# A change to a kernel

A Trainium2 kernel in Tile. Each change is traced through the code before it is run; then its result is given, and at the end why.

## The inputs

From the reference program:

~~~python
D_MODEL = 1024
BATCH = 1
SEQ = 256
DEPTH = 2
GRID_W = 64
CTX_LEN = 256
EPS = 1e-6
NEG_INF = -1e30
N_MOD = 6
D_FF = 4 * D_MODEL
ROPE_BASE = 10000.0
HY_WIDTH = D_MODEL // 2
HY_SHORT = 3
HY_EMB = 33
HY_BANDS = (HY_EMB - 1) // 2
HY_HIDDEN = 64
HY_TARGET = 1e-2
HY_FAST_PCT = 0.3
HY_SLOW_PCT = 1.5
HY_MIN_DECAY = -math.log(HY_TARGET) / HY_SLOW_PCT
HY_MAX_DECAY = -math.log(HY_TARGET) / HY_FAST_PCT
ATT_HEADS = 8
ATT_KV_HEADS = 2
ATT_GROUP = ATT_HEADS // ATT_KV_HEADS
HEAD_DIM = 64
ATT_WIDTH = ATT_HEADS * HEAD_DIM
KV_WIDTH = ATT_KV_HEADS * HEAD_DIM
WINDOW = 128
BLOCK = 128
EV_IN = 3 * HY_WIDTH + ATT_WIDTH + 2 * KV_WIDTH
EV_OUT = HY_WIDTH + ATT_WIDTH
RET_HEADS = 4
RET_DK = D_MODEL // RET_HEADS
RET_DV = 2 * RET_DK
RET_CHUNK = 128
RET_QK = RET_HEADS * RET_DK
RET_V = RET_HEADS * RET_DV
OD_IN = 2 * RET_QK + 3 * RET_V
OD_OUT = RET_V
N_EVEN = (DEPTH + 1) // 2
N_ODD = DEPTH // 2
kernel_name = 'hybrid_hyena_swa_retention_dit'
~~~

The reference program's inputs, by name, type and shape:

~~~text
x: float32 [1, 256, 1024]
c: float32 [1, 1024]
ctx: float32 [1, 256, 1024]
c_ctx: float32 [1024]
ada_w: float32 [2, 1024, 6144]
ada_b: float32 [2, 6144]
norm_mix_g: float32 [2, 1024]
norm_mlp_g: float32 [2, 1024]
mlp_w1: float32 [2, 1024, 4096]
mlp_w2: float32 [2, 4096, 1024]
ev_w_in: float32 [1, 1024, 2304]
ev_w_out: float32 [1, 1024, 1024]
hy_conv_w: float32 [1, 3, 1536]
hy_conv_b: float32 [1, 1536]
hy_w1: float32 [1, 33, 64]
hy_b1: float32 [1, 64]
hy_w2: float32 [1, 64, 64]
hy_b2: float32 [1, 64]
hy_w3: float32 [1, 64, 1024]
hy_freq: float32 [1, 64]
hy_decay: float32 [1, 2, 512]
hy_bias: float32 [1, 512]
attn_sink: float32 [1, 8]
od_w_in: float32 [1, 1024, 8192]
od_w_out: float32 [1, 2048, 1024]
ret_log_rate: float32 [1, 2, 4]
final_g: float32 [1024]
~~~

## The kernel

This version passes the check below. Parts that the changes do not touch are left out, as marked.

~~~python
import math
from contextlib import nullcontext
import numpy as np
import concourse.bass as bass
import concourse.tile as tile
from concourse import mybir
F32 = mybir.dt.float32
F32R = mybir.dt.float32r
BF16 = mybir.dt.bfloat16
AF = mybir.ActivationFunctionType
ALU = mybir.AluOpType
AX = mybir.AxisListType
P = 128
D = 1024
KT = 8
SEQ = 256
TOK = 512
D_FF = 4096
EPS = 1e-6
GRID_W = 64
HY = 512
NFREQ = 256
NEG = -1e30
TWO_PI = 2.0 * math.pi
MAGIC = 1.5 * 2.0**23
RET_HEADS = 4
MLP1_TAGS = ((("qh", "ql"), ("kh0", "kl0")), (("kh1", "kl1"), ("vh", "vl")))
PRIO = 400
NORM_PRIO = 700
START_PRIO = 2000
T2_MLP, T2_EVEN, T2_ODD = 8, 8, 6
EVEN_MORE = 1
SINE2 = 1
W_AT = 3
SLOT0 = (2, 2, 2)
SLOTS = ((1, 1, 1, 1, 1, 1), (1, 1, 1, 1, 1, 1), (1, 1, 1, 1, 1, 1), (1, 0, 1, 0, 0, 0))
SPREAD2 = 2
SH_A, SC_A, G_A, SH_M, SC_M, G_M = range(6)
PAR = {}
_n = 0
for _name, _w in (
    ("cc", 16), ("mix_g0", 8), ("mix_g1", 8), ("mlp_g0", 8), ("mlp_g1", 8), ("fin_g", 8),
    ("ada_b0", 48), ("ada_b1", 48), ("conv_w", 36), ("conv_b", 12),
    ("sink", 8), ("rate", 8), ("hy", 3),
):
    PAR[_name] = (_n, _n + _w)
    _n += _w
N_PAR = _n
CST = {}
_n = 0
for _name, _w in (("ident", 128), ("tneg", 2), ("wf", 2)):
    CST[_name] = (_n, _n + _w)
    _n += _w
N_CST = _n
def unit_list():
    u = []
    def a(name, kts, c0):
        u.append((name, tuple(kts), tuple(range(c0, c0 + 128))))
    def b(name, cols, js=range(4)):
        for j in js:
            u.append((name, (2 * j, 2 * j + 1), tuple(cols)))
    def mlp(layer):
        def w1(g):
            if g == 0:
                b(f"w1_{layer}", range(512))
            for m in range(4 if g == 0 else 0, 8):
                a(f"w1_{layer}", range(8), g * 1024 + m * 128)
        def w2(g):
            for m in range(8):
                a(f"w2_{layer}", range(8 * g, 8 * g + 8), m * 128)
        w1(0)
        for g in range(1, 4):
            w1(g)
            w2(g - 1)
        w2(3)
    iq, ik, iv = 1536, 2048, 2176
    def qcols(t):
        return [*range(iq + 64 * t, iq + 64 * t + 64), *range(iq + 64 * (4 + t), iq + 64 * (4 + t) + 64)]
    b("ev_in", [*range(ik, ik + 128), *range(iv, iv + 128), *qcols(0), *qcols(1)])
    for t in (2, 3):
        u.append(("ev_in", tuple(range(8)), tuple(qcols(t))))
    for i in range(4):
        a("ev_in", range(8), 512 + 128 * i)
        a("ev_in", range(8), 1024 + 128 * i)
    for i in range(4):
        a("ev_in", range(8), 128 * i)
    b("ev_out", range(512), (2, 3, 0, 1))
    for m in range(4, 8):
        a("ev_out", range(8), 128 * m)
    mlp(0)
    for hd in range(RET_HEADS):
        b("od_in", [*range(256 * hd, 256 * hd + 256), *range(1024 + 256 * hd, 1024 + 256 * hd + 256)])
        if 0 < hd < 3:
            od_out_units(u, hd - 1)
        for base in (2048, 4096, 6144):
            b("od_in", range(base + 512 * hd, base + 512 * hd + 512))
    od_out_units(u, 2)
    od_out_units(u, 3)
    mlp(1)
    return u
def od_out_units(u, hd):
    for mp in range(4):
        u.append(("od_out", tuple(range(4 * hd, 4 * hd + 4)), tuple(range(256 * mp, 256 * mp + 256))))
class Build:
    def __init__(self, tc, I, out, dbg=None):
        self.tc, self.nc, self.I, self.out, self.dbg = tc, tc.nc, I, out, dbg
        nc = self.nc
        self.V, self.S, self.G, self.PE = nc.vector, nc.scalar, nc.gpsimd, nc.tensor
        self.queue = []
        self.engines = {mybir.EngineType.PE, mybir.EngineType.Activation, mybir.EngineType.DVE}
        self.n_units = len(unit_list())
        self.unit_made = 0
    def dump(self, name, ap):
        if self.dbg is not None and name in self.dbg:
            self.nc.sync.dma_start(self.dbg[name], ap)
    def mm(self, o, lhsT, rhs, start, stop):
        return self.PE.matmul(o, lhsT=lhsT, rhs=rhs, start=start, stop=stop)
    def mm3(self, o, lhs, rhs, first, last):
        (lh, ll), (rh, rl) = lhs, rhs
        self.mm(o, lh, rh, first, False)
        self.mm(o, lh, rl, False, False)
        self.last_mm = self.mm(o, ll, rh, False, last).ins
    def tt(self, o, a, b, op, eng=None):
        return (eng or self.V).tensor_tensor(o, a, b, op=op)
    def lo(self, o, x, hi, eng=None):
        return self.tt(o, x, hi.bitcast(F32), ALU.subtract, eng)
    def psm(self):
        return self.ps.tile([P, 512], F32, tag="m", name="psm", bufs=3)
    def psa(self):
        return self.ps.tile([P, 512], F32, tag="a", name="psa", bufs=3)
    def four(self):
        return [self.psm(), self.psm(), self.psm(), self.psa()]
    def psd(self):
        return self.ps.tile([P, 512], F32, tag="d", name="psd", bufs=1)
    def psn(self):
        return self.ps.tile([P, 512], F32, tag="n", name="psn", bufs=1)
    def t2(self, n=512):
        return self.tmp2.tile([P, n], F32, tag="t2", name="t2", bufs=self.n_t2)
    def nq(self):
        return self.tmp.tile([P, 512], F32, tag="nq", name="nq", bufs=4)
    def raw(self, src):
        t = self.wp.tile([P, 1024], F32, tag="raw", name="raw", bufs=5)
        self.last_dma = self.nc.sync.dma_start(t, src).ins
        return t
    def unit_raw(self):
        src = self.raw(self.I["w"][self.unit_made])
        self.unit_made += 1
        return src
    def make_unit(self, src=None):
        with self.tc.high_priority(PRIO):
            src = src or self.unit_raw()
            hi = self.wp.tile([P, 1024], F32R, tag="wh", name="wh", bufs=3)
            lo = self.wp.tile([P, 1024], F32R, tag="wl", name="wl", bufs=3)
            self.S.copy(hi, src)
            self.lo(lo, src, hi)
        return hi, lo
    def make_ahead(self):
        if self.unit_made < self.n_units:
            self.queue.append(self.make_unit())
    def unit(self, ahead=2):
        while len(self.queue) < ahead and self.unit_made < self.n_units:
            self.queue.append(self.make_unit())
        return self.queue.pop(0)
    def ada_mm(self, ps, kt, j, n, rhs):
        self.PE.matmul(
            ps[32 * j : 32 * j + 32, 0:n], lhsT=self.csil[:, kt, :], rhs=rhs,
            start=kt == 0, stop=kt == 7, tile_position=(0, 32 * j),
        )
    def ada_out(self, layer, ps, n, runs):
        sb = self.tmp.tile([P, n], F32, tag="ad", name="ad", bufs=1)
# ... lines 171 to 177 left out
        for vec, kt, nk, f in runs:
            nj = nk // nb
            m = self.mod[layer][:, vec, kt : kt + nk]
            p0 = PAR[f"ada_b{layer}"][0] + 8 * vec + kt
            bias = self.par[:, p0 : p0 + nk].rearrange("p (j b) -> p j b", b=nb).unsqueeze(3).to_broadcast([P, nj, nb, 2])
            self.tt(m.rearrange("p (j b) i -> p j b i", b=nb), src[:, f // nb : f // nb + nj, :, 0:2], bias, ALU.add)
            if vec in (SC_A, SC_M):
                g0 = PAR[("mix_g" if vec == SC_A else "mlp_g") + str(layer)][0] + kt
                g = self.par[:, g0 : g0 + nk].unsqueeze(2).to_broadcast([P, nk, 2])
                self.V.scalar_tensor_tensor(m, m, 1.0, g, op0=ALU.add, op1=ALU.mult)
    def ada_first(self, fg):
        raws = []
        for c in range(4):
            raws.append(self.raw(self.I["ada0"][fg, c]))
            if c == W_AT:
                self.first_raw = self.unit_raw()
        self.last_load = self.last_dma
        ps = self.psd() if fg % 2 == 0 else self.psa()
        for c in range(4):
            for h in range(2):
                for j in range(4):
                    self.ada_mm(ps, 2 * c + h, j, P, raws[c][:, 512 * h + P * j : 512 * h + P * j + P])
            if c < 3:
                yield 1
        for _ in self.ada_out(0, ps, P, [(SH_A, 2 * fg, 2, 0), (SC_A, 2 * fg, 2, 2)]):
            yield 1
        yield 1
    def ada(self, layer, *vecs):
        ps = self.psd()
        n = 256 * len(vecs)
        for kt in range(KT):
            raws = [self.raw(self.I["ada"][layer, v, kt]) for v in vecs]
            for j in range(4):
                c = j * n
                self.ada_mm(ps, kt, j, n, raws[c // 1024][:, c % 1024 : c % 1024 + n])
            if kt == KT - 1:
                for x in self.ada_out(layer, ps, n, [(v, 0, 8, 8 * i) for i, v in enumerate(vecs)]):
                    yield x
            yield
    def ada_v(self, layer, vec, n):
        acc = [self.tmp2.tile([P, 1024], F32, tag="ac", name="ac", bufs=2) for _ in range(n)]
        for kt in range(KT):
            src = self.raw(self.I["ada"][layer, vec, kt])
            for i, a in enumerate(acc):
                c = self.csil[:, kt, i : i + 1]
                if kt:
# ... lines 224 to 228 left out
        for j in range(4):
            for i, a in enumerate(acc):
                self.PE.matmul(
                    ps[32 * j : 32 * j + 32, 0:256], lhsT=self.sel[:, i], rhs=a[:, 256 * j : 256 * j + 256],
# ... lines 233 to 237 left out
    def more(self, n=1):
        for _ in range(n):
            while self.adas:
                try:
                    if next(self.adas[0]):
                        return
                    break
                except StopIteration:
                    self.adas.pop(0)
    def all_adas(self):
        while self.adas:
            self.more()
    def square(self, kt, g):
        sq = self.nq()
        self.S.activation(sq[:, g], self.res[:, kt, g], AF.Square)
        return sq
    def sums(self, T, n):
        acc = self.nq()
        g = slice(0, T)
        first = self.square(0, g)
        for kt in range(1, n):
            sq = self.square(kt, g)
            self.tt(acc[:, g], (first if kt == 1 else acc)[:, g], sq[:, g], ALU.add)
        return acc
    def rstd(self, acc, n, g, psr):
        rs = self.rstd_first(acc, n, g)
        self.across(rs, (g.stop - g.start) // P, psr[:, g], self.nq())
        return psr[:, g]
    def rstd_first(self, acc, n, g):
        return self.inv_sqrt(self.rstd_sums(self.rstd_parts(acc, n, g), g), (g.stop - g.start) // P, D)
    def rstd_parts(self, acc, n, g):
        for kt in range(n, KT - 1):
            sq = self.square(kt, g)
            self.tt(acc[:, g], acc[:, g], sq[:, g], ALU.add)
        return [acc] + ([self.square(KT - 1, g)] if n < KT else [])
    def rstd_sums(self, parts, g, ps=None):
        nt = (g.stop - g.start) // P
        ps = self.psa() if ps is None else ps
        for i, x in enumerate(parts):
            for t in range(nt):
                ts = slice(g.start + t * P, g.start + t * P + P)
                self.mm(ps[:, 2 * t : 2 * t + 2], x[:, ts], self.ones[:, 0:2], i == 0 and t == 0, i == len(parts) - 1 and t == nt - 1)
        return ps[:, 0 : 2 * nt].rearrange("p (t x) -> p t x", x=2)[:, :, 0]
    def across(self, rs, n, ps, dg):
        self.mm(ps, self.ones, self.diagonal(rs, n, dg), True, True)
    def diagonal(self, rs, n, dg):
        dg = dg[:, : n * P]
        self.tt(
            dg.rearrange("p (t j) -> p t j", t=n),
            self.ident.unsqueeze(1).to_broadcast([P, n, P]),
            rs.unsqueeze(2).to_broadcast([P, n, P]), ALU.mult,
        )
        return dg
    def inv_sqrt(self, x, n, count, eps=EPS):
        V = self.V
        v, r, a = (self.small.tile([P, 4], F32, tag=f"nw{i}", name="nw")[:, :n] for i in range(3))
        self.S.activation(r, x, AF.Sqrt, bias=self.eps if eps else 0.0, scale=1.0 / count)
        V.tensor_scalar(v, x, 1.0 / count, eps, op0=ALU.mult, op1=ALU.add)
        V.reciprocal(r, r)
        V.scalar_tensor_tensor(a, r, -0.5, r, op0=ALU.mult, op1=ALU.mult)
        self.tt(a, a, v, ALU.mult)
        V.scalar_tensor_tensor(r, a, 1.5, r, op0=ALU.add, op1=ALU.mult)
        return r
    def modulated(self, layer, sh, sc, psr, h, kts, g):
        mod = self.mod[layer]
        parts = []
        for kt in kts:
            t = self.nq()
            for i in range(2):
                s = slice(max(g.start, SEQ * i), min(g.stop, SEQ * i + SEQ))
                if s.start < s.stop:
                    parts.append((kt, t, s, mod[:, sc, kt, i : i + 1], mod[:, sh, kt, i : i + 1]))
        for kt, t, s, a, b in parts:
            r = psr[:, s.start - g.start : s.stop - g.start]
            self.V.scalar_tensor_tensor(t[:, s], self.res[:, kt, s], a, r, op0=ALU.mult, op1=ALU.mult)
            self.last_act = self.S.activation(h[kt][0][:, s], t[:, s], AF.Identity, bias=b).ins
        for kt, t, s, a, b in parts:
            self.last_lo = self.V.scalar_tensor_tensor(h[kt][1][:, s], t[:, s], b, h[kt][0][:, s].bitcast(F32), op0=ALU.add, op1=ALU.subtract).ins
    def norm_late(self, layer, sh, sc, h, part):
        lat = slice(0, SEQ)
        mod = self.mod[layer]
        dg = self.nq()
        self.V.memset(dg[:, SEQ : SEQ + 2], 1.0 / P)
        for i, (hi, lo) in enumerate(self.h_whole):
            x, y = (z.rearrange("p (k t) -> p k t", k=4)[:, :, SEQ:] for z in (hi, lo))
            shift = mod[:, sh, 4 * i : 4 * i + 4, :]
            self.S.copy(x, shift)
            self.lo(y, shift, x)
        with self.tc.high_priority(NORM_PRIO):
            for kt in range(KT):
                r, c = self.res[:, kt, lat], mod[:, sc, kt, 0:1]
                self.S.activation(h[kt][0][:, lat], r, AF.Copy, scale=c)
                self.V.scalar_tensor_tensor(h[kt][1][:, lat], r, c, h[kt][0][:, lat].bitcast(F32), op0=ALU.mult, op1=ALU.subtract)
        acc = self.sums(SEQ, 6)
        with self.tc.manual_schedule(engines={mybir.EngineType.PE}):
            for j in range(3):
                part(j, None, (0, 1))
            sums = self.rstd_sums(self.rstd_parts(acc, 6, lat), lat, self.psd())
            part(3, None, (0, 1))
            with self.tc.high_priority(NORM_PRIO):
                self.diagonal(self.inv_sqrt(sums, 2, D), 2, dg)
            ps = self.psn()
            self.mm(ps[:, : SEQ + 2], self.ones, dg[:, : SEQ + 2], True, True)
            self.rms = self.tmp2.tile([P, SEQ + 2], F32, tag="diff", name="rms", bufs=1)
            with self.tc.high_priority(NORM_PRIO):
                self.S.copy(self.rms, ps[:, : SEQ + 2])
    def norm_proj(self, layer, sh, sc, h, part):
        lat, ctx = slice(0, SEQ), slice(SEQ, TOK)
        acc, both, late = self.begun
        prio = lambda: self.tc.high_priority(NORM_PRIO)
        def mod(g, *kts):
            with prio():
                self.modulated(layer, sh, sc, both if g is lat else other, h, kts, g)
        with self.tc.manual_schedule(engines=self.engines):
            mod(lat, 0, 1)
            late()
            part(0, lat, (0,))
            with prio():
                sums = self.rstd_sums(self.rstd_parts(acc, 6, ctx), ctx)
            part(0, lat, (1,))
            mod(lat, 2, 3)
            with prio():
                dg = self.diagonal(self.inv_sqrt(sums, 2, D), 2, self.nq())
            self.make_ahead()
            part(1, lat, (0,))
            mod(lat, 4, 5)
            with prio():
                other = self.psa()[:, ctx]
                self.mm(other, self.ones, dg, True, True)
            part(1, lat, (1,))
            mod(ctx, 0, 1)
            part(2, lat, (0, 1))
            mod(ctx, 2, 3)
            part(0, ctx, (0, 1))
            mod(ctx, 4, 5)
            self.make_ahead()
            part(1, ctx, (0, 1))
            mod(lat, 6, 7)
            part(2, ctx, (0, 1))
            mod(ctx, 6, 7)
            self.make_ahead()
            part(3, lat, (0, 1))
            part(3, ctx, (0, 1))
    def split(self, pool, tag, src, n):
        hi = pool.tile([P, n], F32R, tag=tag, name="hi")
        lo = pool.tile([P, n], F32R, tag=tag, name="lo")
        self.S.copy(hi, src)
        self.lo(lo, src, hi)
        return hi, lo
    def add_res(self, ps, layer, vec, m, g):
        for i in range(2):
            s = slice(max(g.start, SEQ * i), min(g.stop, SEQ * i + SEQ))
            if s.start < s.stop:
                r = self.res[:, m, s]
                self.V.scalar_tensor_tensor(r, ps[:, s], self.mod[layer][:, vec, m, i : i + 1], r, op0=ALU.mult, op1=ALU.add)
    def split_part(self, h, pss):
        us = {}
        def part(j, g, xs):
            if j not in us:
                us[j] = self.unit(1)
            wh, wl = us[j]
            for x in xs:
                kt = 2 * j + x
                for m in range(4):
                    c = x * 512 + m * 128
                    g = g or slice(0, SEQ + 2)
                    self.mm3(
                        pss[m][:, g], (wh[:, c : c + 128], wl[:, c : c + 128]), (h[kt][0][:, g], h[kt][1][:, g]),
                        kt == 0 and g.start == 0, kt == 7 and (g.stop == TOK or self.T == SEQ),
                    )
        return part
    def proj_k(self, h, pss, kts, first, last, u=None, x0=0, ms=range(4)):
        wh, wl = u or self.unit()
        for x, kt in enumerate(kts):
            for m in ms:
                c = (x + x0) * 512 + m * 128
                self.mm3(pss[m], (wh[:, c : c + 128], wl[:, c : c + 128]), h[kt], first and x == 0, last and x == len(kts) - 1)
    def proj_a(self, h, T, ps=None, u=None, g=None, kts=range(8)):
        ps = self.psm() if ps is None else ps
        wh, wl = u or self.unit()
        g = g or slice(0, T)
        for kt in kts:
            c = kt * 128
            self.mm3(ps[:, g], (wh[:, c : c + 128], wl[:, c : c + 128]), (h[kt][0][:, g], h[kt][1][:, g]), kt == 0, kt == 7)
        return ps
    def tail(self, h, T, layer, vec, ms):
        lat, ctx = slice(0, SEQ), slice(SEQ, TOK)
        acc = self.sums(TOK, 6)
        us = [self.unit(1) for _ in ms]
        pss = [self.psm() for _ in ms]
        both = self.psn()[:, lat]
        prio = lambda: self.tc.high_priority(NORM_PRIO)
        with self.tc.manual_schedule(engines=self.engines):
            self.proj_a(h, T, pss[0], us[0], lat)
            with prio():
                self.add_res(pss[0], layer, vec, ms[0], lat)
            self.make_ahead()
            self.proj_a(h, T, pss[1], us[1], lat)
            with prio():
                self.add_res(pss[1], layer, vec, ms[1], lat)
            self.proj_a(h, T, pss[0], us[0], ctx, kts=range(4))
            with prio():
                rs = self.rstd_first(acc, 6, lat)
                dg = self.diagonal(rs, 2, self.nq())
            self.proj_a(h, T, pss[0], us[0], ctx, kts=range(4, 8))
            self.add_res(pss[0], layer, vec, ms[0], ctx)
            self.proj_a(h, T, pss[1], us[1], ctx, kts=range(5))
            with prio():
                self.mm(both, self.ones, dg, True, True)
            self.make_ahead()
            self.proj_a(h, T, pss[1], us[1], ctx, kts=range(5, 8))
        self.begun = acc, both, lambda: self.add_res(pss[1], layer, vec, ms[1], ctx)
    def mlp(self, layer, T, spread=0, pool=None):
        tc = self.tc
        with nullcontext(pool) if pool else tc.tile_pool(name="mlp", bufs=1, reuse_waits="tile") as pool:
            if layer == 0:
                self.tmp2, self.n_t2 = pool, T2_MLP
            TW = T if layer == 0 else T + 2
            h = self.h_tiles(pool, TW)
            self.T = T
            first = self.four()
            part = self.split_part(h, first)
            if layer == 0:
                self.norm_proj(layer, SH_M, SC_M, h, part)
            else:
                self.norm_late(layer, SH_M, SC_M, h, part)
            hid = {}
            end = self.last_mm
            def evac(g, m, ps):
                if m == 0:
                    tags = [("hh", "hl")] * 2 if layer == 0 else MLP1_TAGS[g % 2]
                    hid[g] = [[pool.tile([P, 4 * T], F32R, tag=x, name="hid", bufs=1 if layer else 4) for x in pair] for pair in tags]
                hh, hl = hid[g][m // 4]
                sl = slice((m % 4) * T, (m % 4) * T + T)
                q = self.t2()
                if layer == 0:
                    r = self.t2()
                    self.S.activation(r[:, :T], ps[:, :T], AF.Relu)
                    self.tt(q[:, :T], r[:, :T], r[:, :T], ALU.mult)
                else:
                    self.tt(q[:, :TW], ps[:, :TW], self.rms, ALU.mult)
                def rest():
                    if layer:
                        self.S.activation(q[:, :T], q[:, :T], AF.Relu, bias=q[:, T : T + 1])
                        self.S.activation(q[:, :T], q[:, :T], AF.Square)
                    self.S.copy(hh[:, sl], q[:, :T])
                    self.lo(hl[:, sl], q[:, :T], hh[:, sl])
                return rest
            def w1(g):
                m0 = 0
                if g == 0:
                    m0 = 4
                    for rest in [evac(g, m, ps) for m, ps in enumerate(first)]:
                        rest()
                for m in range(m0, 8):
                    evac(g, m, self.proj_a(h, TW, self.psa() if layer and g == 0 and m < 6 else None))()
                    with self.tc.issue_after(end), self.tc.issue_after(self.last_lo):
                        self.more(spread)
            def w2(g):
                hs = []
                for kt in range(8):
                    hh, hl = hid[g][kt // 4]
                    sl = slice((kt % 4) * T, (kt % 4) * T + T)
                    hs.append((hh[:, sl], hl[:, sl]))
                if layer and g == 3:
                    self.final(hs)
# ... lines 504 to 515 left out
    def h_tiles(self, pool, T):
        h = []
        self.h_whole = []
        for i in range(2):
            hh = pool.tile([P, 4 * T], F32R, tag=f"hx{i}", name="hx")
            hl = pool.tile([P, 4 * T], F32R, tag=f"hy{i}", name="hy")
            self.h_whole.append((hh, hl))
            h += [(hh[:, j * T : j * T + T], hl[:, j * T : j * T + T]) for j in range(4)]
        return h
    def sine(self, o, ps, n, par):
        V = self.V
        fr, b = par
        a = self.t2()[: 64, :n]
        k = self.t2()[: 64, :n]
        V.tensor_scalar(a, ps, b, fr, op0=ALU.add, op1=ALU.mult)
        yield
        V.tensor_scalar(k, a, 1.0 / TWO_PI, MAGIC, op0=ALU.mult, op1=ALU.add)
        yield
        V.tensor_scalar(k, k, MAGIC, None, op0=ALU.subtract)
        yield
        c1 = 6.28125
# ... lines 537 to 544 left out
    def filter_loads(self, pool):
        nc, I = self.nc, self.I
        self.hp = pool.tile([64, 384], F32, tag="c2", name="hyp")
        nc.sync.dma_start(self.hp, I["hyp"])
        row = pool.tile([1, 1536], F32, tag="pt", name="row")
        nc.sync.dma_start(row, I["hyrow"])
        for i in range(4):
            nc.sync.dma_start(self.res[:, 2 * i : 2 * i + 2], I["x"][:, 2 * i : 2 * i + 2])
        w3 = pool.tile([64, 1024], F32, tag="pt", name="w3")
        self.filter_in = w3, row
    def start(self, pool, h):
        tc, nc, V, S, G = self.tc, self.nc, self.V, self.S, self.G
        hp, (w3, row) = self.hp, self.filter_in
        everything = slice(0, TOK)
        engines = {mybir.EngineType.PE, mybir.EngineType.Activation, mybir.EngineType.DVE}
        b1, b2, fr = (self.par[:64, PAR["hy"][0] + i : PAR["hy"][0] + i + 1] for i in range(3))
        t0 = CST["tneg"][0]
        hid = pool.tile([64, 512], F32, tag="c2", name="hid")
        dexp = pool.tile([P, 2, 2, 512], F32, tag="zt", name="dexp")
        ht = self.ht = pool.tile([P, 2, 2, 512], F32, tag="zt", name="ht")
        def steps(g, n=99):
            for _ in range(n):
                if next(g, 0) == 0:
                    break
        with tc.manual_schedule(engines=engines):
            sq = {}
            def square(kt):
                sq[kt] = self.t2()
                S.activation(sq[kt], self.res[:, kt], AF.Square)
            def add(a, b, eng=None):
                self.tt(sq[a], sq[a], sq.pop(b), ALU.add, eng)
            def table(f):
                S.activation(self.small.tile([P, 4], F32, tag="pre", name="pre")[:, 0:1], self.eps, f)
# ... lines 578 to 587 left out
            for i in range(2):
                dec.append(self.psm())
                self.mm(dec[i], self.ones[0:1, :], row[:, 512 * i : 512 * i + 512], True, True)
            sine = self.sine(hid[:, 0:256], pm1[:64, :256], 256, (fr, b1))
# ... lines 592 to 611 left out
            table(AF.Sqrt)
            ada = self.ada_first(0)
            steps(ada, 1)
            nc.sync.dma_start(w3, self.I["w3"])
            rs = self.inv_sqrt(self.rstd_sums([sq[0]], everything), 4, D)
            def hts(t):
                psh = [self.psd() if t else self.psa(), self.psa()]
                for i in range(2):
                    self.mm(psh[i], hid[:, 256 + P * t : 384 + P * t], w3[:, 512 * i : 512 * i + 512], True, True)
                for i in range(2):
                    self.tt(ht[:, t, i], psh[i], dexp[:, t, i], ALU.mult)
            steps(ada, 3)
            psr = self.psn()
            self.across(rs, 4, psr, self.t2())
            sine = self.sine(hid[:, 256:512], pm2[:64, :256], 256, (fr, b2))
            steps(sine, SINE2)
            u = self.make_unit(self.first_raw)
            steps(ada)
            for fg in range(4):
                ks = (2 * fg, 2 * fg + 1)
                for kt in ks:
                    self.modulated(0, SH_A, SC_A, psr, h, (kt,), everything)
                if fg < 3:
                    ada = self.ada_first(fg + 1)
                    steps(ada, 2)
                if fg == 0:
                    pss = self.four()
                    steps(sine)
                pk = lambda x, ms: self.proj_k(h, pss, ks[x : x + 1], fg == 0 and x == 0, fg == 3 and x == 1, u, x, ms)
                if fg == 2:
                    steps(ada, 2)
                pk(0, range(4))
                if fg == 1:
                    hts(0)
                if fg < 3:
                    v = self.make_unit(self.first_raw)
                if fg == 2:
                    steps(ada)
                    hts(1)
                    G.memset(ht[0:1, 0, 1, :], 0.0)
                    acc = None
                    for i in range(4):
                        x = self.t2()
                        S.activation(x, ht[:, i // 2, i % 2], AF.Square)
                        if i:
                            self.last_sum = self.tt(acc, acc, x, ALU.add, self.G).ins
                        else:
                            acc = x
                    self.ht_sums = acc
                pk(1, (0, 1))
                if fg < 3:
# ... lines 663 to 668 left out
    def filter_norm(self, pool):
        nc, V, S, G = self.nc, self.V, self.S, self.G
        ht = self.ht
        rs = self.inv_sqrt(self.rstd_sums([self.ht_sums], slice(0, 512), self.psd()), 4, 1, 0.0)
        yield 1
        rn = self.nq()
        psr = self.psd()
        self.across(rs, 4, psr, self.t2())
        S.copy(rn, psr)
        yield 1
        bias = self.nq()
        ps = self.psd()
        self.mm(ps, self.ones[0:1, :], self.filter_in[1][:, 1024:], True, True)
        S.copy(bias, ps)
        eo = pool.tile([P, 2, 2, 512], F32, tag="zt", name="eo")
        with self.tc.issue_after(self.last_sum):
            self.tt(eo[:, 0], ht[:, :, 0], ht[:, :, 1], ALU.add, G)
            self.tt(eo[:, 1], ht[:, :, 0], ht[:, :, 1], ALU.subtract, G)
        self.eo, self.rn, self.hybias = eo, rn, bias
    def filter(self, pool):
        nc, V, S = self.nc, self.V, self.S
# ... lines 690 to 692 left out
        self.hr = pool.tile([P, 2, 512], F32, tag="hr", name="hr")
        self.hi = pool.tile([P, 2, 512], F32, tag="hi", name="hi")
        self.hn = pool.tile([P, 512], F32, tag="hn", name="hn")
        def spec(o, tab, which, ft, real):
            ps = self.psm()
            for t in range(2):
                self.mm(ps, dft[:, tab, t, ft * 128 : ft * 128 + 128], eo[:, which, t], t == 0, t == 1)
            a = self.t2()
            self.tt(a, ps, rn, ALU.mult)
            if real:
                self.tt(a, a, bias, ALU.add)
            S.activation(o, a, AF.Copy, scale=self.cst[:, w0 + ft : w0 + ft + 1])
# ... lines 705 to 710 left out
        spec(self.hn, 1, 0, 0, True)
        t = self.t2()
        S.copy(t[0:1, :], self.hn[0:1, :])
        S.copy(self.hn, self.hr[:, 0])
        S.copy(self.hn[0:1, :], t[0:1, :])
        yield 1
    def conv(self, ps, idx, u=None):
        w0, b0 = PAR["conv_w"][0], PAR["conv_b"][0]
        w = [self.par[:, w0 + 12 * j + idx : w0 + 12 * j + idx + 1] for j in range(3)]
        u = self.t2() if u is None else u
        self.S.activation(u, ps, AF.Identity, scale=w[1], bias=self.par[:, b0 + idx : b0 + idx + 1])
        pv = ps.rearrange("p (g t) -> p g t", g=2)
        uv = u.rearrange("p (g t) -> p g t", g=2)
        self.V.scalar_tensor_tensor(uv[:, :, 1:], pv[:, :, :-1], w[0], uv[:, :, 1:], op0=ALU.mult, op1=ALU.add)
        self.V.scalar_tensor_tensor(uv[:, :, :-1], pv[:, :, 1:], w[2], uv[:, :, :-1], op0=ALU.mult, op1=ALU.add)
        return u
    def rope2d(self, ps, pool):
        return self.rope2d_of(self.rope2d_in(ps), pool)
    def rope2d_in(self, ps):
        x = self.t2()
        self.S.copy(x, ps)
        return x
    def rope2d_of(self, x, pool):
        sw = self.t2()
        lat = x[:, :SEQ]
        self.V.stream_shuffle(sw[:, :SEQ], lat, mask=[(i + 16) % 32 for i in range(32)])
        self.tt(sw[:, :SEQ], sw[:, :SEQ], self.rope[:, 1], ALU.mult)
        self.tt(lat, lat, self.rope[:, 0], ALU.mult)
        self.tt(lat, lat, sw[:, :SEQ], ALU.add)
        return self.split(pool, "c2", x, 512)
    def even(self):
        tc, nc, V, S, G, I = self.tc, self.nc, self.V, self.S, self.G, self.I
        with tc.tile_pool(name="even", bufs=1, reuse_waits="tile") as pool0:
            class Sized:
                bufs = {"c2": 10, "zt": 2, "x0": 1, "y": 4, "pt": 4}
                def tile(self, shape, dt, tag, name):
                    return pool0.tile(shape, dt, tag=tag, name=name, bufs=self.bufs.get(tag, 1))
            pool = Sized()
            self.tmp2, self.n_t2 = pool0, T2_EVEN
            self.rope = pool.tile([P, 2, SEQ], F32, tag="rope", name="rope")
            self.mask = pool.tile([P, 2, P], BF16, tag="mask", name="mask")
            self.identb = pool.tile([P, P], BF16, tag="identb", name="identb")
            self.dft_raw = pool.tile([P, 3, 2, 256], F32, tag="x0", name="dftraw")
            hy = [pool.tile([P, 2048], F32R, tag="y", name="hy") for _ in range(4)]
            cols = lambda kt: slice((kt % 4) * 512, (kt % 4) * 512 + 512)
            h = [(hy[2 * (kt // 4)][:, cols(kt)], hy[2 * (kt // 4) + 1][:, cols(kt)]) for kt in range(8)]
            everything = slice(0, TOK)
            self.filter_loads(pool)
            pss = self.start(pool, h)
            self.first_prio.close()
            with tc.issue_after(self.last_load):
                nc.sync.dma_start(self.dft_raw, I["dft"])
                nc.sync.dma_start(self.rope, I["rope2"])
                mask_f = self.t2(256)
                nc.sync.dma_start(mask_f, I["mask2"])
            V.tensor_copy(self.mask, mask_f.rearrange("p (a b) -> p a b", a=2))
# ... lines 767 to 771 left out
            vz = pool.tile([P, 4, P], F32, tag="v", name="v")
            dft = []
            later = []
            def turn(i, z):
                if not zt:
                    zt.extend(pool.tile([P, 4, 512], F32R, tag="zt", name="zt") for _ in range(2))
                pz = self.psm()
                for t in range(4):
                    self.PE.transpose(pz[:, t * P : t * P + P], z[:, t * P : t * P + P], self.ident)
                pz3 = pz.rearrange("p (t c) -> p t c", t=4)
                cs = slice(P * i, P * i + P)
                S.copy(zt[0][:, :, cs], pz3)
                self.lo(zt[1][:, :, cs], pz3, zt[0][:, :, cs])
            def item(n):
                nonlocal x0
                ps, u = self.psm(), self.unit()
                self.proj_a(h, TOK, ps, u, kts=range(4))
                yield
                self.proj_a(h, TOK, ps, u, kts=range(4, 8))
                before, later[:] = later[:], []
                if n < 10:
                    i = (n - 2) // 2
                    c = self.conv(ps, (8 if n % 2 else 4) + i, self.nq())
                    if n % 2 == 0:
                        x1[i] = c
                    else:
                        self.tt(c, x1.pop(i), c, ALU.mult)
                        later.append(lambda: turn(i, c))
                else:
                    if x0 is None:
                        x0 = pool.tile([P, 4, 512], F32, tag="x0", name="x0")
# ... lines 803 to 808 left out
            with tc.manual_schedule(engines={mybir.EngineType.PE}):
                with tc.issue_after(self.last_act):
                    k = self.rope2d(pk, pool)
                    vsb = self.t2()
                    S.copy(vsb, pv)
                    q[0] = self.rope2d(pq0, pool)
# ... lines 815 to 828 left out
                def halves():
                    for n in range(2, 14):
                        yield from item(n)
                        if n == 2:
                            yield from self.filter(pool)
                fill = halves()
                def slot(n=1):
                    for _ in range(n):
                        next(fill, 0)
# ... lines 838 to 842 left out
                for n in range(4):
                    for x in range(3):
                        heads[n][1][x]()
                        slot(SLOTS[n][2 * x])
                        if n < 3:
                            heads[n + 1][0][x]()
                        slot(SLOTS[n][2 * x + 1])
                    heads[n][2]()
                raws = [self.raw(I["dft2"][i]) for i in range(2)]
                dh, dl = (pool.tile([P, 3, 2, 256], F32R, tag="pt", name="dft") for _ in range(2))
# ... lines 853 to 861 left out
            S.activation(self.small.tile([P, 4], F32, tag="pre", name="pre"), self.last_sm, AF.Sqrt)
            Y = {}
            for g in range(2):
                yh = pool.tile([P, 2, 2, 512], F32R, tag="y", name="yh")
                yl = pool.tile([P, 2, 2, 512], F32R, tag="y", name="yl")
                Y[g] = (yh, yl)
                for ft in range(2):
                    fs = slice(ft * 128, ft * 128 + 128)
                    zz = []
                    for tab in range(2):
                        ps = self.psa()
                        for t in range(2):
                            self.mm3(ps, (dft[tab][0][:, t, fs], dft[tab][1][:, t, fs]), (zt[0][:, 2 * g + t], zt[1][:, 2 * g + t]), t == 0, t == 1)
                        zz.append(ps)
                    zr, zi = zz
                    hr, hi = self.hr[:, ft], self.hi[:, ft]
                    hr2 = hr if ft else self.hn
                    for ri, (a1, b1, a2, b2, op) in enumerate(((zr, hr, zi, hi, ALU.subtract), (zr, hi, zi, hr2, ALU.add))):
                        a, b = self.t2(), self.t2()
                        self.tt(a, a1, b1, ALU.mult)
                        self.tt(b, a2, b2, ALU.mult)
# ... lines 883 to 889 left out
            ch = pool.tile([P, 4, 512], F32R, tag="zt", name="ch")
            cl = pool.tile([P, 4, 512], F32R, tag="zt", name="cl")
            for ct in range(4):
                ps = self.psa()
                cs = slice(ct * P, ct * P + P)
                for g in range(2):
                    n = 0
                    for ft in range(2):
                        for ri in range(2):
# ... lines 899 to 903 left out
                            n += 1
                u = self.t2()
                self.tt(u, ps, x0[:, ct], ALU.mult)
                S.copy(ch[:, ct], u)
# ... lines 908 to 911 left out
            for m in range(4):
                self.add_res(pss[m], 0, G_A, m, everything)
            self.add_res(self.proj_a(cat, TOK), 0, G_A, 4, everything)
            self.add_res(self.proj_a(cat, TOK), 0, G_A, 5, everything)
            self.tail(cat, TOK, 0, G_A, (6, 7))
    def attention(self, pool, t, k, vz, cat):
        V, S = self.V, self.S
        half = [slice(64 * u, 64 * u + 64) for u in range(2)]
        e = [[], []]
        st = [[self.small.tile([P, 4], F32, tag=f"at{i}", name="at", bufs=4) for i in range(4)] for _ in range(2)]
# ... lines 922 to 939 left out
        def softmax(x, u, ps):
# ... lines 941 to 949 left out
            V.tensor_scalar(nm[:, xs], mx[:, xs], -0.125, nsink, op0=ALU.mult, op1=ALU.min)
            p = self.t2()
            for c in range(2 if x == 2 else 1):
                cs = slice(c * SEQ, c * SEQ + SEQ) if x == 2 else slice(0, 512)
                S.activation(p[:, cs], ps[:, cs], AF.Exp, bias=nm[:, x + c : x + c + 1], scale=0.125, accum_out=sm[:, x + c : x + c + 1])
            e[u].append(p)
            if x == 2:
                S.activation(es, nm, AF.Exp, bias=sink, scale=1.0)
# ... lines 958 to 964 left out
        def turn(x):
            if not turned:
                turned.extend(pool.tile([P, 6, SEQ], F32, tag="pt", name="pt") for _ in range(2))
# ... lines 968 to 982 left out
        def values():
            ps = self.psn()
            for keys, n, cols in ((range(4), 4, slice(0, SEQ)), (range(2, 4), 2, slice(SEQ, 512))):
                for i, kt in enumerate(keys):
                    for u in range(2):
                        self.PE.matmul(
                            ps[half[u], cols], lhsT=vz[:, kt, half[u]], rhs=turned[u][:, kt if n == 4 else kt + 2],
                            start=i == 0, stop=i == n - 1, tile_position=(0, 64 * u),
                        )
            cat[4 + t] = self.split(pool, "c2", ps, 512)
        return [lambda x=x: scores(x) for x in range(3)], [lambda x=x: turn(x) for x in range(3)], values
    def odd(self, stop=False):
        tc, nc, V, S, G, I = self.tc, self.nc, self.V, self.S, self.G, self.I
        with tc.tile_pool(name="odd", bufs=1, reuse_waits="tile") as pool:
            self.tmp2, self.n_t2 = pool, T2_ODD
            h = self.h_tiles(pool, TOK)
            rope = pool.tile([P, 6, SEQ], F32, tag="rope", name="rope1")
            nc.sync.dma_start(rope, I["rope1"])
            diff = pool.tile([P, 2, 512], F32, tag="diff", name="diff")
            nc.sync.dma_start(diff, I["diff"])
            tri = pool.tile([P, 2, P], F32, tag="tri", name="tri")
            nc.sync.dma_start(tri, I["tri"])
            lg = pool.tile([P, 8], F32, tag="lg", name="lg")
            r0 = PAR["rate"][0]
            banks, part = self.qk_part(h)
            self.norm_proj(1, SH_A, SC_A, h, part)
            with self.tc.issue_after(self.last_act):
                S.activation(lg, self.par[:, r0 : r0 + 8], AF.Exp)
            V.tensor_scalar(lg, lg, -1.0, None, op0=ALU.mult)
            def rot(dst, x, c, s, sign):
                pc = self.t2().rearrange("p (a b) -> p a b", a=2)
                pn = self.t2().rearrange("p (a b) -> p a b", a=2)
                cb = rope[:, c].unsqueeze(1).to_broadcast([P, 2, SEQ])
                sb = rope[:, s].unsqueeze(1).to_broadcast([P, 2, SEQ])
                self.tt(pc, x, cb, ALU.mult)
                self.tt(pn, x, sb, ALU.mult)
                for d, sg in zip(dst, sign):
                    a, b = (ALU.subtract, ALU.add) if sg > 0 else (ALU.add, ALU.subtract)
                    self.tt(d[:, 0], pc[:, 0], pn[:, 1], a)
                    self.tt(d[:, 1], pc[:, 1], pn[:, 0], b)
            def heads_qk(hd):
# ... lines 1024 to 1031 left out
                qh = pool.tile([P, 2, 2, SEQ], F32R, tag="qh", name="qh")
                ql = pool.tile([P, 2, 2, SEQ], F32R, tag="ql", name="ql")
                k = [
                    (pool.tile([P, 2, TOK], F32R, tag=f"kh{d}", name="kh"), pool.tile([P, 2, TOK], F32R, tag=f"kl{d}", name="kl"))
# ... lines 1036 to 1038 left out
                def put(hi, lo, x):
                    S.copy(hi, x)
                    self.lo(lo, x, hi)
# ... lines 1042 to 1054 left out
            def values():
# ... lines 1056 to 1064 left out
                vh = pool.tile([P, 4, 512], F32R, tag="vh", name="vh")
                vl = pool.tile([P, 4, 512], F32R, tag="vl", name="vl")
# ... lines 1067 to 1070 left out
            def scores(hd, q, k):
                out = []
                for d in range(2):
                    E = self.t2()
# ... lines 1075 to 1082 left out
                    sh = pool.tile([P, 896], F32R, tag=f"sh{d}", name="sh")
                    sl = pool.tile([P, 896], F32R, tag=f"sl{d}", name="sl")
# ... lines 1085 to 1099 left out
            def gates():
                sg = pool.tile([P, 2, 2, 512], F32, tag="sg", name="sg")
# ... lines 1102 to 1118 left out
            def outs(s, v, sg):
                for t in range(2):
                    ss = self.small.tile([P, 4], F32, tag="ss", name="ss")[:, :2]
# ... lines 1122 to 1134 left out
            def yt(sg):
                yh = pool.tile([P, 4, SEQ], F32R, tag="yh", name="yth", bufs=2)
                yl = pool.tile([P, 4, SEQ], F32R, tag="yl", name="ytl", bufs=2)
                for t in range(2):
                    ps = self.psa()
                    for b in range(4):
                        self.PE.transpose(ps[:, b * P : b * P + P], sg[:, 0, t, b * P : b * P + P], self.ident)
                    src = ps.rearrange("p (b c) -> p b c", b=4)
                    ts = slice(t * P, t * P + P)
                    S.copy(yh[:, :, ts], src)
                    self.lo(yl[:, :, ts], src, yh[:, :, ts])
                return yh, yl
            def od_out(y, mps=range(4)):
                for mp in mps:
                    wh, wl = self.unit()
                    ps = self.psa()
                    for x in range(2):
                        for b in range(4):
                            c = b * 256 + x * 128
                            self.mm3(ps[:, x * SEQ : x * SEQ + SEQ], (wh[:, c : c + 128], wl[:, c : c + 128]), (y[0][:, b], y[1][:, b]), b == 0, b == 3)
                    for x in range(2):
                        m = 2 * mp + x
                        r = self.res[:, m, :SEQ]
                        V.scalar_tensor_tensor(r, ps[:, x * SEQ : x * SEQ + SEQ], self.mod[1][:, G_A, m, 0:1], r, op0=ALU.mult, op1=ALU.add)
# ... lines 1159 to 1179 left out
    def qk_part(self, h):
        banks = [self.psm() for _ in range(3)]
        us = {}
        def part(j, g, xs):
            if j not in us:
                us[j] = self.unit(1)
            wh, wl = us[j]
            for x in xs:
                kt = 2 * j + x
                for b in (2,) if g.start else (0, 1):
                    for m in range(2):
                        c = x * 512 + (m + (2 if b else 0)) * 128
                        self.mm3(
                            banks[b][:, m * SEQ : m * SEQ + SEQ], (wh[:, c : c + 128], wl[:, c : c + 128]),
                            (h[kt][0][:, g], h[kt][1][:, g]), kt == 0 and m == 0, kt == 7 and m == 1,
                        )
        return banks, part
    def run(self, stop=None):
        tc, nc, V, S, G, I = self.tc, self.nc, self.V, self.S, self.G, self.I
        from contextlib import ExitStack
        with ExitStack() as es:
            self.keep = es.enter_context(tc.tile_pool(name="keep", bufs=1))
            self.small = es.enter_context(tc.tile_pool(name="small", bufs=2))
            self.tmp = es.enter_context(tc.tile_pool(name="tmp", bufs=1))
            self.wp = es.enter_context(tc.tile_pool(name="wp", bufs=3))
            self.ps = es.enter_context(tc.tile_pool(name="ps", bufs=4, space=bass.MemoryType.PSUM))
# ... lines 1206 to 1208 left out
            self.par = keep.tile([P, N_PAR], F32, tag="par", name="par")
            nc.sync.dma_start(self.par, I["par"])
            self.cst = keep.tile([P, N_CST], F32, tag="cst", name="cst")
            nc.sync.dma_start(self.cst, I["cst"])
            self.ident = self.cst[:, CST["ident"][0] : CST["ident"][1]]
            self.res = keep.tile([P, KT, TOK], F32, tag="res", name="res")
            self.ones = keep.tile([P, P], F32, tag="ones", name="ones")
            V.memset(self.ones, 1.0)
            self.eps = keep.tile([P, 1], F32, tag="eps", name="eps")
            V.memset(self.eps, EPS)
            self.csil = keep.tile([P, KT, 32], F32, tag="csil", name="csil")
            V.memset(self.csil, 0.0)
            self.sel = keep.tile([P, 2, 32], F32, tag="sel", name="sel")
# ... lines 1222 to 1224 left out
            self.nsink = keep.tile([P, 8], F32, tag="nsink", name="nsink")
            s0 = PAR["sink"][0]
            V.tensor_scalar(self.nsink, self.par[:, s0 : s0 + 8], -1.0, None, op0=ALU.mult)
            self.mod = [keep.tile([P, 6, KT, 2], F32, tag=f"mod{i}", name="mod") for i in range(2)]
# ... lines 1229 to 1239 left out
    def final(self, hs):
        lat = slice(0, SEQ)
# ... lines 1242 to 1244 left out
        sums = self.psd()
        def product(m):
            ps = self.proj_a(hs, SEQ)
            with self.tc.high_priority(NORM_PRIO):
                self.add_res(ps, 1, G_M, m, lat)
        def scale(m):
            with self.tc.high_priority(NORM_PRIO):
                scaled[m] = self.t2(SEQ)
                g = self.par[:, f0 + m : f0 + m + 1]
                if m < 7:
                    self.S.activation(scaled[m], self.res[:, m, lat], AF.Copy, scale=g)
                else:
                    self.V.tensor_scalar(scaled[m], self.res[:, m, lat], g, None, op0=ALU.mult)
        def turn(m):
            for t in range(2):
                c = (m % 4) * P
                self.PE.transpose(banks[t][m // 4][:, c : c + P], scaled[m][:, t * P : t * P + P], self.ident)
# ... lines 1262 to 1279 left out
        with self.tc.high_priority(NORM_PRIO):
            rs = self.inv_sqrt(sums, 2, D)
            for t in range(2):
                y = self.wp.tile([P, 1024], F32, tag="raw", name="y", bufs=5)
# ... lines 1284 to 1336 left out
def arrange(a):
    f = {}
    def feat(v):
        return np.asarray(v).reshape(-1, P).T
# ... lines 1341 to 1347 left out
    def put(name, v):
        par[:, PAR[name][0] : PAR[name][1]] = v
# ... lines 1350 to 1357 left out
    put("sink", np.tile(a["attn_sink"], (P, 1)))
    put("rate", np.tile(a["ret_log_rate"][0].reshape(1, 8), (P, 1)))
# ... lines 1360 to 1381 left out
    for n, (name, kts, cols) in enumerate(units):
# ... lines 1383 to 1390 left out
def kernel(**inputs):
# ... lines 1392 to 1395 left out
    I = {
        n: nc.dram_tensor(f"in_{n}", v.shape, mybir.dt.from_np(v.dtype), kind="ExternalInput").ap()
        for n, v in arrays.items()
    }
    out = nc.dram_tensor("out", (2, P, D), F32, kind="ExternalOutput").ap()
# ... lines 1401 to 1405 left out
~~~

## The check

Each version is built for the chip and then run in the instruction-level simulator with its race detector on. The run must end, and the outputs must be finite and agree with the reference within bounds. A version can fail by a data race, a semaphore race, a deadlock, NaN or inf, wrong values, a read of memory that it has not written, or a refusal by the build. The simulator fills memory that was never written with NaN and refuses most reads of bytes that still belong to an earlier tile. Tile gives a tile its slot at its first write; tiles of one tag take their slots in the order in which the code first writes them, while other ready work may be reordered; a deadlock over slots is found when the kernel is built.

## Change 1, to the kernel above

~~~diff
--- before.py
+++ after.py
@@ -33,7 +33,7 @@
 SINE2 = 1
 W_AT = 3
 SLOT0 = (2, 2, 2)
-SLOTS = ((1, 1, 1, 1, 1, 1), (1, 1, 1, 1, 1, 1), (1, 1, 1, 1, 1, 1), (1, 0, 1, 0, 0, 0))
+SLOTS = ((1, 1, 1, 1, 0, 2), (1, 1, 1, 1, 1, 1), (1, 1, 1, 1, 1, 1), (1, 0, 1, 0, 0, 0))
 SPREAD2 = 2
 SH_A, SC_A, G_A, SH_M, SC_M, G_M = range(6)
 PAR = {}
@@ -106,7 +106,7 @@
         self.tc, self.nc, self.I, self.out, self.dbg = tc, tc.nc, I, out, dbg
         nc = self.nc
         self.V, self.S, self.G, self.PE = nc.vector, nc.scalar, nc.gpsimd, nc.tensor
-        self.queue = []
+        self.queue, self.los = [], []
         self.engines = {mybir.EngineType.PE, mybir.EngineType.Activation, mybir.EngineType.DVE}
         self.n_units = len(unit_list())
         self.unit_made = 0
@@ -311,8 +311,12 @@
             r = psr[:, s.start - g.start : s.stop - g.start]
             self.V.scalar_tensor_tensor(t[:, s], self.res[:, kt, s], a, r, op0=ALU.mult, op1=ALU.mult)
             self.last_act = self.S.activation(h[kt][0][:, s], t[:, s], AF.Identity, bias=b).ins
-        for kt, t, s, a, b in parts:
-            self.last_lo = self.V.scalar_tensor_tensor(h[kt][1][:, s], t[:, s], b, h[kt][0][:, s].bitcast(F32), op0=ALU.add, op1=ALU.subtract).ins
+            self.los.append((h[kt], t, s, b))
+            self.lows(2)
+    def lows(self, lag=0):
+        while len(self.los) > lag:
+            h, t, s, b = self.los.pop(0)
+            self.last_lo = self.V.scalar_tensor_tensor(h[1][:, s], t[:, s], b, h[0][:, s].bitcast(F32), op0=ALU.add, op1=ALU.subtract).ins
     def norm_late(self, layer, sh, sc, h, part):
         lat = slice(0, SEQ)
         mod = self.mod[layer]
@@ -351,16 +355,18 @@
         with self.tc.manual_schedule(engines=self.engines):
             mod(lat, 0, 1)
             late()
+            with prio():
+                parts = self.rstd_parts(acc, 6, ctx)
+            mod(lat, 2, 3)
             part(0, lat, (0,))
             with prio():
-                sums = self.rstd_sums(self.rstd_parts(acc, 6, ctx), ctx)
+                sums = self.rstd_sums(parts, ctx)
             part(0, lat, (1,))
-            mod(lat, 2, 3)
             with prio():
                 dg = self.diagonal(self.inv_sqrt(sums, 2, D), 2, self.nq())
             self.make_ahead()
+            mod(lat, 4, 5)
             part(1, lat, (0,))
-            mod(lat, 4, 5)
             with prio():
                 other = self.psa()[:, ctx]
                 self.mm(other, self.ones, dg, True, True)
@@ -370,13 +376,15 @@
             mod(ctx, 2, 3)
             part(0, ctx, (0, 1))
             mod(ctx, 4, 5)
+            part(1, ctx, (0, 1))
             self.make_ahead()
-            part(1, ctx, (0, 1))
             mod(lat, 6, 7)
             part(2, ctx, (0, 1))
             mod(ctx, 6, 7)
+            part(3, lat, (0, 1))
+            with prio():
+                self.lows()
             self.make_ahead()
-            part(3, lat, (0, 1))
             part(3, ctx, (0, 1))
     def split(self, pool, tag, src, n):
         hi = pool.tile([P, n], F32R, tag=tag, name="hi")
@@ -631,6 +639,7 @@
                 ks = (2 * fg, 2 * fg + 1)
                 for kt in ks:
                     self.modulated(0, SH_A, SC_A, psr, h, (kt,), everything)
+                    self.lows()
                 if fg < 3:
                     ada = self.ada_first(fg + 1)
                     steps(ada, 2)
~~~

### Trace

1. The diff, hunk by hunk.
- `SLOTS[0]` becomes `(1, 1, 1, 1, 0, 2)`: one `next(fill, 0)` moves behind `heads[1][0][2]()`. Tags `m`, `raw`, `wh`, `wl`.
- `__init__` adds the list `self.los`.
- `modulated` no longer writes the lo halves at its end. It queues `(h[kt], t, s, b)` and calls `self.lows(2)`, so the two newest entries stay pending. This touches `h[kt][1]` and the `nq` tile `t` (`bufs=4`).
- `norm_proj`, first hunk: `rstd_parts` and `mod(lat, 2, 3)` move ahead of `part(0, lat, (0,))`, and `mod(lat, 4, 5)` ahead of `part(1, lat, (0,))`. Tags `nq`, `a`.
- `norm_proj`, second hunk: `make_ahead` calls move (tags `wh`, `wl`, `bufs=3`), and `self.lows()` comes before `part(3, ctx, (0, 1))`.
- `start`: `self.lows()` follows each `modulated`.

2. `start`. `modulated(0, SH_A, SC_A, psr, h, (kt,), everything)` makes two parts, columns 0:256 and 256:512. The list grows to 2, `lows(2)` pops nothing, and `lows()` pops both. The instruction order equals the earlier one, and the list is empty when `norm_proj` begins.

3. Is every lo half written before its matmul reads it? `part(j, g, xs)` reads `h[2j+x][1][:, g]`. With g of 256 columns each kt gives one entry. L means lat, C means ctx.
- `mod(lat,0,1)`: pending L0, L1.
- `mod(lat,2,3)`: writes L0, L1. `part(0, lat, ...)` reads L0, L1.
- `mod(lat,4,5)`: writes L2, L3. `part(1, lat, ...)` reads L2, L3.
- `mod(ctx,0,1)`: writes L4, L5. `part(2, lat)` reads them.
- `mod(ctx,2,3)`: writes C0, C1. `part(0, ctx)` reads them.
- `mod(ctx,4,5)`: writes C2, C3. `part(1, ctx)` reads them.
- `mod(lat,6,7)`: writes C4, C5. `part(2, ctx)` reads them.
- `mod(ctx,6,7)`: writes L6, L7. `part(3, lat)` reads them.
- `lows()`: writes C6, C7. `part(3, ctx)` reads them.
All sixteen halves are written ahead of their readers, and the list ends empty.

4. Does the longer life of `t` overfill tag `nq`? A slot is taken at the first write and freed after the last access. `tail` leaves `acc = self.sums(TOK, 6)` in `self.begun`. Its lat squares and `dg` have their last readers inside `tail`, while `acc` is still needed for the ctx columns. That is 1 of 4.

5. `mod(lat, 0, 1)` under `manual_schedule(engines=self.engines)`, which holds PE, Activation and DVE. The line `self.V.scalar_tensor_tensor(t[:, s], self.res[:, kt, s], a, r, ...)` writes t0, then t1. The list has length 1, then 2, so neither lo is issued. Live: acc, t0, t1, which is 3 of 4. `late()` writes only `res`.

6. `parts = self.rstd_parts(acc, 6, ctx)`. The loop `range(6, 7)` squares kt 6 into sq6, which takes slot 4 of 4. The add `self.tt(acc[:, g], acc[:, g], sq[:, g], ALU.add)` is its only reader and frees it. `self.square(KT - 1, g)` writes sq7 into that slot. Live: acc, t0, t1, sq7, which is 4 of 4.

7. `mod(lat, 2, 3)`. The DVE write of t2 is a fifth tile, and it stands before `self.lows(2)` in the loop body. What could free a slot?
- t0's last reader is the L0 lo, a DVE instruction that follows the write of t2 in the code and in the manual order.
- t1's last reader comes later again, behind the write of t3.
- acc and sq7 are last read by the PE matmuls of `rstd_sums(parts, ctx)`. These follow `part(0, lat, (0,))` in the manual PE order, and that call's `self.mm(o, lh, rl, False, False)` reads `h[0][1]`, which is L0.
Under the written order, every one of the four holders waits on the L0 lo, and the L0 lo sits behind the t2 write that needs a slot. This is a closed cycle.

8. Can reordering open it? The L0 lo is ready early, since its inputs t0 and `h[0][0]` exist. Outside a manual region it could overtake the t2 write. Here the region names DVE and PE, and the code uses it to fix the interleave line by line. The Trainium skill does not say what `manual_schedule` does. Its page "PSUM — Partial Sum Buffer" states that the VectorE queue is strict FIFO and that matmuls start and complete in program order, so once the code order is the queue order nothing overtakes. `high_priority(NORM_PRIO)` covers both DVE instructions alike.

9. Check of the count against `bufs=4` in the earlier version. There t0 and t1 are freed inside `mod(lat, 0, 1)`. Then acc, sq6 and sq7 give at most 3, and `rstd_sums` precedes `mod(lat, 2, 3)`. Afterwards t2, t3, dg, t4, t5 are each freed by readers that come earlier than the tile four places later. In `tail`, acc, sq6, sq7 and dg fit in 4. The constant agrees with the old order, and the change leaves it at 4 while the peak rises to 5.

10. A later point, had step 7 been passed. After `mod(lat,2,3)` t2 and t3 are pending and dg is written. `mod(lat,4,5)` writes t4 as the fourth, frees t2, and writes t5. In `mod(ctx,0,1)` dg is gone after `self.mm(other, ...)`, leaving 3 live. From there on the peak is three tiles, so step 7 is the single tight place.

11. Units. `part(0)` pops u0. If two were queued by `tail`, the first `make_ahead` makes u2 as the third. The second `make_ahead` follows `part(0, ctx)` and `part(1, ctx)`, so u0 and u1 are done. `part(3, lat)` pops u3 before the third `make_ahead`. Three slots suffice, and the pop order of the queue is unchanged.

12. Accumulation flags. In `split_part`, `kt == 0 and g.start == 0` is still the first matmul on each bank, and kt 7 of ctx the last. `qk_part` keeps kt 0, m 0 first per bank. `other` and `sums` take tag `a` beside one tile of `four()`, 3 of 3 at most. `late()` still writes `res[:, 7, ctx]` before `square(7, ctx)`.

13. `SLOTS[0]` still sums to 6, so the total of `slot` steps is unchanged and `fill` reaches the same end. The bodies of `scores` and `turn` are left out, so the effect on slot use there is not traced.

14. Weighing. The lo writes, unit order and flags are sound. The one fault found is the slot cycle of step 7, first met in `norm_proj` called from `mlp(0)`, and again in `odd`. It is certain wherever DVE and PE keep the manual order. A deadlock over slots is found at build, so it would come before any simulated fault, including one from the `SLOTS` move. The forecast is a deadlock on tag `nq` at the write of t2 in `mod(lat, 2, 3)`.

Verdict before the run: it deadlocks (chance of passing: 10 in 100).

### Result

The version deadlocked.

~~~text
DeadlockException: Deadlock detected!
Tile raw_2919 (needed by I-2920, InstDMACopy from kernel.py::143) is waiting for a slot of tag 'raw' (without tag= or offset=, a tile's tag is its name) of pool 'wp' (bufs=5); all of that tag's slots are held by raw_2608, raw_2744, raw_2816, raw_2876, raw_2914.
Tile nq_2560 (needed by I-2562, InstTensorScalarPtr from kernel.py::312) is waiting for a slot of tag 'nq' (without tag= or offset=, a tile's tag is its name) of pool 'tmp' (bufs=4); all of that tag's slots are held by nq_2371, nq_2548, nq_2549, nq_2558.
If the tiles on a line above must be live at the same time, raise bufs= for their tag or give some of them another tag.
  line 1410, in kernel: with tile.TileContext(nc, schedule_with_timeline_sim=True) as tc:
~~~

## Trying a fix

Step 7 found it. nq_2560, first written at line 312 by I-2562, is t2 of `mod(lat, 2, 3)`; the four named holders fill `bufs=4`. raw_2919, with `bufs=5` full, likely queues behind the stalled weight splits. A repair must write L0 and L1 before t2.

~~~diff
--- before.py
+++ after.py
@@ -356,4 +356,5 @@
             mod(lat, 0, 1)
             late()
+            self.lows()
             with prio():
                 parts = self.rstd_parts(acc, 6, ctx)
~~~

Draining after `late()` frees t0 and t1, so acc, sq6 and sq7 make 3. With sq6 freed, t2 and t3 bring the count to 4. Later, t2, t3, dg and t4 make 4, and the L2 lo frees a slot for t5. Both callers of `norm_proj` get the cure, no space is added and the other lags stay. A fault hidden behind the first, in left-out lines, is the remaining risk. Chance of passing: 87 in 100.

The patched version passed the check.

The pass confirms that the slot cycle is gone in both callers of `norm_proj`; the patched version was not run on a chip. The patch cures the fault and gives up the lag of L0 and L1 only. "A repair must write L0 and L1 before t2" is too strong: L1 could follow the t2 write if it preceded t3's, and another tag for `t`, with slots enough for its three live tiles, would also break the cycle. The `raw` reading guessed at stalled splits.

## Why change 1 failed

The deciding rule is the check's: a slot is given at the first write, in code order within a tag, and a deadlock over slots is found at build. The kernel before the change was protected because it wrote the lo halves inside `modulated`, so the last readers of t0 and t1 did not stand behind the write of t2 when kt 2 needed its slot.

On a chip. The build stops while the instructions are being ordered, so no program exists and nothing reaches a chip.

The trace in hindsight. Step 7 decided it, and it holds, as does the count in step 9. The message confirms the tag, the count of four holders and the waiting instruction; it names the holders by number only.

Step 8 rested on a reading of `manual_schedule` as a fixed order; the deadlock bears it out. Step 13 left the `SLOTS` move untraced because its lines were left out. The patched version keeps that move and the reordered calls, and its pass settles them for this check, along with steps 11 and 12. Step 3's order changes only in that L0 and L1 are written sooner. The repeat in `odd` named in step 14 was never reported on its own, and the patched version does not have it, since the added `self.lows()` stands in `norm_proj`, which both calls share.

To carry over. When a change defers the last reader of a scratch tile inside a manually scheduled region, count the live tiles of that tag at each first write against `bufs`, including tiles carried in from an earlier function. If the tag is full, check whether some holder's last reader, on whichever engine, can run without waiting for the new write, either through its engine's order or through the data that it needs. If none can, the build finds a deadlock.
